# Two-layer trunk: gated short convolution, then chunked gated delta-rule layer

A Trainium2 kernel in Tile, and a series of changes to it. Each change is traced through the code, then its result is given.

Layer 0 feeds an output projection and norm whose result goes to `d_x1` and to the split operands `uh` and `ul`. Layer 1 runs as Python generators ordered by their yields: `gemm` projects and convolves each head, `prep` builds the triangular inverse `E` for four 128-column chunks, `scan` carries the state `S`, and `norm_out` stores its normed result to `d_o`; `sample` does the same for the short sequences. TensorE products of high and low halves accumulate in PSUM, each sum within one bank; VectorE and ScalarE evacuate them, and GpSimd helps to combine the results in SBUF. Tags with one or two slots recycle SBUF and PSUM, and Tile derives the semaphores from the reads and writes. The output projection weights of layer 1 are partly preloaded into `wopB` once `bw2` and `sp` are closed.

## The inputs

The reference program's inputs, by name, type and shape:

~~~text
x_prompt: float32 [1, 1024, 1024]
x_sample: float32 [8, 8, 1024]
state_conv_a: float32 [1, 8, 2, 1024]
state_conv_b: float32 [1, 8, 3, 3072]
state_ssm_b: float32 [1, 8, 8, 128, 128]
c_prompt: float32 [1, 1024]
c_sample: float32 [8, 1024]
w_mod: float32 [2, 1024, 3072]
b_mod: float32 [2, 3072]
ln_g: float32 [2, 1024]
ln_b: float32 [2, 1024]
wa_in: float32 [1, 1024, 4096]
wa_conv: float32 [1, 3, 1024]
wa_out: float32 [1, 1024, 1024]
wb_in: float32 [1, 1024, 4112]
wb_conv: float32 [1, 4, 3072]
wb_a_log: float32 [1, 8]
wb_dt_bias: float32 [1, 8]
wb_norm: float32 [1, 128]
wb_out: float32 [1, 1024, 1024]
~~~

## The kernel

This version passes the check below. Parts that the changes do not touch are left out, as marked.

~~~python
from contextlib import ExitStack
import concourse.bass as bass
import concourse.tile as tile
from concourse import mybir
from concourse._compat import with_exitstack
F32 = mybir.dt.float32
F32R = mybir.dt.float32r
F16 = mybir.dt.float16
BF16 = mybir.dt.bfloat16
I32 = mybir.dt.int32
AF = mybir.ActivationFunctionType
ALU = mybir.AluOpType
PSUM = bass.MemoryType.PSUM
DRAM = bass.MemoryType.DRAM
P = 128
D = 1024
KT = 8
SEQ = 1024
NB = 8
TS = 8
NS = NB * TS
NT = SEQ + NS
H = 8
ALPHA = 4.0 ** 0.25
LN_EPS = 1e-5
NORM_EPS = 1e-6
GROUPS = ((0, 384), (384, 384), (768, 320))
NEG = -1e30
SC = 1024.0
NPRE = 5
DOUBLE = ("qg", "vt", "kt", "att")
HALF = 31.0
LEVELS = (2, 4, 8, 16, 32, 64)
CONSTS = {
    "cons": (("ident", P), ("lev", 64 * len(LEVELS)), ("bsel", NB)),
    "cong": (("tri", P), ("btri", P), ("bones", P), ("ones", P), ("lmask", P), ("lmasks", P), ("m1", P)),
    "conm": (("sel", 16), ("selp", P), ("sels", NS)),
}
def const_width(group):
    return sum(w for _, w in CONSTS[group])
def const_view(t, name):
    for group in CONSTS.values():
        off = 0
        for n, w in group:
            if n == name:
                return t[:, off:off + w]
            off += w
    raise KeyError(name)
def bc(ap, axis, shape):
    return ap.unsqueeze(axis).broadcast_to(shape)
@with_exitstack
def tile_trunk(ctx, tc, I, O):
    nc = tc.nc
    V, A, G, T, SY = nc.vector, nc.scalar, nc.gpsimd, nc.tensor, nc.sync
    cst = ctx.enter_context(tc.tile_pool(name="cst", bufs=1))
    wpool = ctx.enter_context(tc.tile_pool(name="wpool", bufs=2))
    dram = ctx.enter_context(tc.tile_pool(name="dram", bufs=1, space=DRAM))
    uctx = ctx.enter_context(ExitStack())
    upool = uctx.enter_context(tc.tile_pool(name="upool", bufs=1))
    cons = cst.tile([P, const_width("cons")], F32, name="cons")
    ident = const_view(cons, "ident")
    lev = const_view(cons, "lev")
    bsel = const_view(cons, "bsel")
    id16 = cst.tile([P, P], F16, name="id16")
    idsc = cst.tile([P, P], F16, name="idsc")
    m1 = cst.tile([P, P], F16, name="m1")
    d_y = [dram.tile([KT, P, NT], F32, name=f"d_y{l}") for l in range(2)]
    d_x1 = dram.tile([NT, D], F32, name="d_x1")
    d_gate = dram.tile([2, P, D], F32, name="d_gate")
    d_rows = dram.tile([2, 68, P], F32, name="d_rows")
    d_L = dram.tile([17, P, 4 * P], F32, name="d_L")
    d_o = dram.tile([KT, P, NT], F32, name="d_o")
    sh = [cst.tile([P, KT, 9], F32, name=f"sh{l}") for l in range(2)]
    sc = [cst.tile([P, KT, 9], F32, name=f"sc{l}") for l in range(2)]
    bm = cst.tile([P, 2, 24], F32, name="bm")
    lng = cst.tile([P, KT], F32, name="lng")
    lnb = cst.tile([P, KT], F32, name="lnb")
    wac = cst.tile([P, KT, 3], F32, name="wac")
    wbc = cst.tile([P, 24, 4], F32, name="wbc")
    nrm = cst.tile([P, 1], F32, name="nrm")
    uh = [upool.tile([P, KT, w], F32R, name=f"uh{g}") for g, (_, w) in enumerate(GROUPS)]
    ul = [upool.tile([P, KT, w], F32R, name=f"ul{g}") for g, (_, w) in enumerate(GROUPS)]
    def split(hi, lo, src):
        A.activation(hi, src, AF.Copy)
        V.tensor_tensor(lo, src, hi.bitcast(F32), ALU.subtract)
    def load_w(src, m=P):
        wr = wpool.tile([P, KT, P], F32, name="wr", bufs=1)
        wh = wpool.tile([P, KT, P], F32R, name="wh")
        wl = wpool.tile([P, KT, P], F32R, name="wl")
        SY.dma_start(wr[:, :, :m], src)
        split(wh[:, :, :m], wl[:, :, :m], wr[:, :, :m])
        return wh, wl
    def mm_k(ps, wh, wl, g, k, m=P):
        w = GROUPS[g][1]
        s, e = k == 0, k == KT - 1
        T.matmul(ps[:m, :w], lhsT=wh[:, k, :m], rhs=uh[g][:, k, :], start=s, stop=False)
        T.matmul(ps[:m, :w], lhsT=wh[:, k, :m], rhs=ul[g][:, k, :], start=False, stop=False)
        T.matmul(ps[:m, :w], lhsT=wl[:, k, :m], rhs=uh[g][:, k, :], start=False, stop=e)
    def unit(pool, wh, wl, g, m=P):
        ps = pool.tile([P, 512], F32, name="g")
        for k in range(KT):
            mm_k(ps, wh, wl, g, k, m)
        return ps
    def rsqrt(pool, x, n, tag, rows=P):
        y = pool.tile([P, n], F32, name=tag + "y")[:rows]
        t = pool.tile([P, n], F32, name=tag + "t")[:rows]
        V.tensor_scalar(t.bitcast(I32), x.bitcast(I32), 1, None, ALU.logical_shift_right)
        V.tensor_scalar(y.bitcast(I32), t.bitcast(I32), -1, 0x5f3759df, ALU.mult, ALU.add)
        for _ in range(3):
            V.tensor_tensor(t, y, x, ALU.mult)
            V.scalar_tensor_tensor(t, t, -0.5, y, ALU.mult, ALU.mult)
            V.scalar_tensor_tensor(y, t, 1.5, y, ALU.add, ALU.mult)
        return y
    def load_wo(l, k, pool):
        wr = wpool.tile([P, KT, P], F32, name="wr", bufs=1).rearrange("p a b -> p (a b)")
        woh = pool.tile([P, D], F32R, name="woh%d" % k)
        wol = pool.tile([P, D], F32R, name="wol%d" % k)
        SY.dma_start(wr, I["wo"][l, k])
        split(woh, wol, wr)
        return woh, wol
    def out_proj(l, wk, po, wo, gP, gS, finish, nb, ln_in=None):
        ys, pss, xts = {}, {}, {}
        def rows(t):
            return (P if t < KT else NS), t * P
        def load_x(t):
            n, o = rows(t)
            xt = xts[t] = wk.tile([P, D], F32, name="xt", bufs=3 if l else 2)
            src = (I["x_p"][o:o + n] if t < KT else I["x_s"]) if l == 0 else d_x1[o:o + n]
            SY.dma_start(xt[:n], src)
            if l == 1:
                G.tensor_tensor(xt[:n], xt[:n], ln_in[0][:n], ALU.mult)
                G.tensor_tensor(xt[:n], xt[:n], ln_in[1][:n], ALU.add)
        def load_y(t, hf):
            n, o = rows(t)
            yr = wk.tile([P, 4, P], F32, name="yr", bufs=3)
            yh = wk.tile([P, 4, P], F32R, name="yh", bufs=nb)
            yl = wk.tile([P, 4, P], F32R, name="yl", bufs=nb)
            SY.dma_start(yr[:, :, :n], d_y[l][4 * hf:4 * hf + 4, :, o:o + n].rearrange("k p t -> p k t"))
            split(yh[:, :, :n], yl[:, :, :n], yr[:, :, :n])
            ys[t, hf] = yh, yl
        def mm(t, hf, nhs=(0, 1)):
            n, o = rows(t)
            if t not in pss:
                pss[t] = po.tile([P, 2, 512], F32, name="po")
            yh, yl = ys[t, hf]
            for q in range(4):
                k = 4 * hf + q
                for lhs, w, a, b in ((yh, 0, True, False), (yh, 1, False, False), (yl, 0, False, True)):
                    for nh in nhs:
                        T.matmul(pss[t][:n, nh], lhsT=lhs[:, q, :n], rhs=wo[k][w][:, 512 * nh:512 * nh + 512],
                                 start=(k == 0 and a), stop=(k == KT - 1 and b))
        def norm(t):
# ... lines 153 to 155 left out
            st = wk.tile([P, 2, 6], F32, name="st", bufs=2)
            mv = wk.tile([P, 2], F32, name="mv", bufs=2)
            ve = wk.tile([P, 1], F32, name="ve", bufs=2)
            nm = wk.tile([P, 1], F32, name="nm", bufs=2)
            for nh in range(2):
                c = slice(512 * nh, 512 * nh + 512)
                tmp = wk.tile([P, 512], F32, name="tmp", bufs=2)
# ... lines 163 to 197 left out
    with ExitStack() as actx:
        ast = actx.enter_context(tc.tile_pool(name="ast", bufs=1))
        gateP = ast.tile([P, D], F32, name="gateP")
        gateS = ast.tile([P, D], F32, name="gateS")
        sA = ExitStack()
        aw = sA.enter_context(tc.tile_pool(name="aw", bufs=2))
        pa = sA.enter_context(tc.tile_pool(name="pa", bufs=6, space=PSUM))
        st_a = aw.tile([P, KT, NB, 2], F32, name="st_a", bufs=1)
        cap = aw.tile([P, KT, 2], F32, name="cap", bufs=1)
        cas = aw.tile([P, KT, NB, 2], F32, name="cas", bufs=1)
        sM = ExitStack()
        mp = sM.enter_context(tc.tile_pool(name="mod", bufs=2, side="right"))
        pm = sM.enter_context(tc.tile_pool(name="pm", bufs=1, space=PSUM))
        cT = mp.tile([P, KT, 9], F32, name="cT", bufs=1)
        csT = mp.tile([P, KT, 32], F32, name="csT", bufs=1)
# ... lines 213 to 216 left out
        conm = mp.tile([P, const_width("conm")], F32, name="conm", bufs=1)
# ... lines 218 to 221 left out
        def mod_part(l, j):
            ps = pm.tile([P, 512], F32, name="mps")
            for half in range(2):
                wm = mp.tile([P, 4, 512], F32, name="wm", bufs=3)
                SY.dma_start(wm, I["wm"][l, j, :, 4 * half:4 * half + 4, :])
                for q in range(4):
                    T.matmul(ps[32 * q:32 * q + 32, :], lhsT=csT[:, 4 * half + q, :], rhs=wm[:, q, :],
                             start=(half == 0), stop=(half == 1), skip_group_check=True)
            part = mp.tile([P, 512], F32, name="part")
            A.activation(part, ps, AF.Copy)
            return part
        def mod_cols(l, j):
            part = mod_part(l, j)
            ps = pm.tile([P, 4, 16], F32, name="mp2")
            for q in range(4):
                T.matmul(ps[:, q, 0:9], lhsT=part[:, q * P:(q + 1) * P], rhs=const_view(conm, "sel")[:, 0:9], start=True, stop=True)
            for q, dst in ((0, sh[l]), (2, sc[l])):
                b0 = (0 if q == 0 else KT) + 2 * j
                V.tensor_tensor(dst[:, 2 * j:2 * j + 2, :], ps[:, q:q + 2, 0:9],
                                bc(bm[:, l, b0:b0 + 2], 2, [P, 2, 9]), ALU.add)
            V.tensor_scalar(sc[l][:, 2 * j:2 * j + 2, :], sc[l][:, 2 * j:2 * j + 2, :], 1.0, None, ALU.add)
        def mod_gate(l, j, gp, gs):
            part = mod_part(l, 4 + j)
            bg = mp.tile([P, 512], F32, name="bg", bufs=1)
            SY.dma_start(bg, I["b_mod"][l, 2 * D + 512 * j:2 * D + 512 * (j + 1)].partition_broadcast(P))
            c = slice(512 * j, 512 * j + 512)
            ps = pm.tile([P, 512], F32, name="mp2")
            T.matmul(ps, lhsT=const_view(conm, "selp"), rhs=part, start=True, stop=True)
            V.tensor_tensor(gp[:, c], ps, bg, ALU.add)
            ps = pm.tile([P, 512], F32, name="mp2")
            T.matmul(ps[:NS], lhsT=const_view(conm, "sels"), rhs=part, start=True, stop=True)
            V.tensor_tensor(gs[:NS, c], ps[:NS], bg[:NS], ALU.add)
        W0 = []
        first = [[pa.tile([P, 512], F32, name="g") for _ in range(3)] for _ in range(2)]
        for j in range(4):
# ... lines 257 to 259 left out
            for k in (2 * j, 2 * j + 1):
                xr = mp.tile([P, NT], F32, name="xr")
                uf = mp.tile([P, NT], F32, name="uf")
# ... lines 263 to 276 left out
        def chan_a(j, pre=None):
            get = {}
            def gemm(kind, i, g):
                if pre is not None and i < 2:
                    return pre[i][g]
                if i not in get:
                    get[i] = load_w(I["wa"][4 * j + i])
                return unit(pa, get[i][0], get[i][1], g)
            sz = aw.tile([P, NT], F32, name="sz")
            cs = aw.tile([P, NT], F32, name="cs")
            xb = aw.tile([P, 1106], F32, name="xb")
            acc = aw.tile([P, 1104], F32, name="acc", bufs=1)
# ... lines 289 to 325 left out
        g1P = mp.tile([P, NT], F32, name="xr")[:, :D]
        g1S = mp.tile([P, NT], F32, name="uf")[:, :D]
# ... lines 328 to 332 left out
        wop = actx.enter_context(tc.tile_pool(name="wop", bufs=1, side="right"))
# ... lines 334 to 343 left out
        wk = sO.enter_context(tc.tile_pool(name="wkA", bufs=1))
        po = sO.enter_context(tc.tile_pool(name="poA", bufs=3, space=PSUM))
        ptr = sO.enter_context(tc.tile_pool(name="ptr", bufs=2, space=PSUM))
        gp = wk.tile([P, KT, 9], F32, name="gp", bufs=1)
        bp = wk.tile([P, KT, 9], F32, name="bp", bufs=1)
# ... lines 349 to 351 left out
        def finish_a(t, n, o, xh):
            SY.dma_start(d_x1[o:o + n], xh[:n])
            g, off = (t // 3, (t % 3) * P) if t < KT else (2, 2 * P)
            for hf in range(2):
                tp = ptr.tile([P, 512], F32, name="g")
                uf = wk.tile([P, 4, P], F32, name="uf", bufs=2)
# ... lines 358 to 373 left out
    with ExitStack() as bctx:
        gc = bctx.enter_context(tc.tile_pool(name="gc", bufs=1))
        pgb = bctx.enter_context(tc.tile_pool(name="pgb", bufs=2, space=PSUM))
        pt = bctx.enter_context(tc.tile_pool(name="pt", bufs=2, space=PSUM))
        psc = bctx.enter_context(tc.tile_pool(name="psc", bufs=1, space=PSUM))
        st_b = gc.tile([P, 24, NB, 3], F32, name="st_b")
        cbp = gc.tile([P, 24, 3], F32, name="cbp")
        cbs = gc.tile([P, 24, NB, 3], F32, name="cbs")
        SY.dma_start(st_b, I["st_b"])
        beta = gc.tile([P, 68], F32, name="beta")
        neg = gc.tile([P, 68], F32, name="neg")
        ktf = gc.tile([P, 68], F32, name="ktf")
        Gc = gc.tile([P, 2, 68], F32, name="Gc")
        egl = gc.tile([P, 68], F32, name="egl")
        bsc = gc.tile([P, 68], F32, name="bsc")
        bis = gc.tile([P, 68], F32, name="bis")
        sB = ExitStack()
        bw = sB.enter_context(tc.tile_pool(name="bw", bufs=1))
        sB2 = ExitStack()
        bw2 = sB2.enter_context(tc.tile_pool(name="bw2", bufs=1))
        gt = tc.tile_pool(name="gt", bufs=1)
        gtp = gt.__enter__()
        def gates():
            cong = gtp.tile([P, const_width("cong")], F32, name="cong")
            SY.dma_start(cong, I["cong"])
            V.tensor_copy(m1, const_view(cong, "m1"))
            def tmp(name, w=68):
                return gtp.tile([P, w], F32, name=name)
            ba = bw.tile([P, 1152], F32, name="xb", bufs=2)[:16]
            adt = gtp.tile([P, 2, 8], F32, name="adt")
# ... lines 404 to 410 left out
            ps = pt.tile([P, 9, 16], F32, name="t0")
            for c in range(9):
                T.transpose(out=ps[:, c, :], in_=ba[:, c * P:(c + 1) * P], identity=ident[:16, :16])
            X = gtp.tile([P, 2, 68], F32, name="X")
            AD = gtp.tile([P, 2, 68], F32, name="AD")
# ... lines 416 to 440 left out
            ps = pt.tile([P, 2, 68], F32, name="t1")
# ... lines 442 to 449 left out
            pr = pt.tile([P, 2, P], F32, name="t0")
            T.transpose(out=pr[:68, 0], in_=Gc[:, 0], identity=ident)
            T.transpose(out=pr[:68, 1], in_=eg, identity=ident)
            rows = gtp.tile([68, 2, P], F32, name="rows")
# ... lines 454 to 463 left out
            for q in range(17):
                rb = gtp.tile([P, 4, P], F32, name="rb", bufs=2)
# ... lines 466 to 471 left out
                yield 2
        def silu_s(dst, acc):
            av = acc[:, 1024:1112].rearrange("p (b t) -> p b t", t=11)
            A.activation(dst.rearrange("p (b t) -> p b t", t=TS), av[:, :, 3:11], AF.Silu)
        heads = {}
        def gemm():
            for h in range(H):
                p, hp = h // 2, h % 2
                if hp == 0:
                    heads[-1 - p] = (bw2.tile([P, 1, 2, P], F32, name="kqs", bufs=2), bw2.tile([P, P], F32, name="vss", bufs=2))
                kqs, vss = heads[-1 - p]
                hs = slice(64 * hp, 64 * hp + 64)
                kq = [bw.tile([P, 4, 2, P], F32, name="kq%d" % hf, bufs=2) for hf in range(2)]
                vT = [bw2.tile([P, 512], F32, name="vT%d" % hf) for hf in range(2)]
                heads[h] = (kq, vT)
                for w, ci in enumerate((h, 8 + h, 16 + h)):
                    wh, wl = load_w(I["wb"][3 * h + w])
                    xb = bw.tile([P, 1152], F32, name="xb", bufs=2)[:, :1115]
                    acc = bw.tile([P, 1112], F32, name="acc")
                    xsv = xb[:, 1027:].rearrange("p (b t) -> p b t", t=11)
                    G.memset(xb[:, 0:3], 0.0)
                    G.tensor_copy(xsv[:, :, 0:3], st_b[:, ci])
                    for g, (o, n) in enumerate(GROUPS):
                        ps = unit(pgb, wh, wl, g)
                        np_ = min(n, SEQ - o)
                        A.activation(xb[:, 3 + o:3 + o + np_], ps[:, :np_], AF.Copy)
                        if np_ < n:
                            A.activation(xsv[:, :, 3:11], ps[:, np_:n].rearrange("p (b t) -> p b t", t=TS), AF.Copy)
                        if g < 2:
                            yield 7
                    V.tensor_scalar(acc, xb[:, 0:1112], wbc[:, ci, 0:1], None, ALU.mult)
                    for i in (1, 2, 3):
                        for c in (slice(0, 556), slice(556, 1112)):
                            V.scalar_tensor_tensor(acc[:, c], xb[:, c.start + i:c.stop + i], wbc[:, ci, i:i + 1], acc[:, c],
                                                   ALU.mult, ALU.add)
                    G.tensor_copy(cbp[:, ci], xb[:, 1024:1027])
                    G.tensor_copy(cbs[:, ci], xsv[:, :, 8:11])
                    for hf in range(2):
                        a = acc[:, 512 * hf:512 * hf + 512]
                        if w == 2:
                            A.activation(vT[hf], a, AF.Silu)
                        else:
                            A.activation(kq[hf][:, :, 1 - w], a.rearrange("p (c t) -> p c t", t=P), AF.Silu)
                    silu_s(vss[:, hs] if w == 2 else kqs[:, 0, 1 - w, hs], acc)
                    yield 7
                done(("gemm", h))
            SY.dma_start(O["cb_p"], cbp)
            SY.dma_start(O["cb_s"], cbs)
            for h in range(H):
                wh, wl = load_w(I["wb"][24 + h])
                sz = bw.tile([P, 1152], F32, name="xb", bufs=2)
                for g, (o, n) in enumerate(GROUPS):
                    ps = unit(pgb, wh, wl, g)
                    A.activation(sz[:, o:o + n], ps[:, :n], AF.Silu)
                    yield 5
                while not {("norm", h, 0), ("norm", h, 1), ("sample", h // 2)} <= finished:
                    yield 2
                ot = bw.tile([P, 1112], F32, name="acc")[:, :NT]
                SY.dma_start(ot, d_o[h])
                G.tensor_tensor(ot, ot, sz[:, :NT], ALU.mult)
                SY.dma_start(d_y[1][h], ot)
        def transp(src_list, tg, dst=None):
            ps = pt.tile([P, 4, P], F32, name=tg)
            for c, s in enumerate(src_list):
                T.transpose(out=ps[:, c], in_=s, identity=ident)
            return ps
        def sumsq(ps, nu, tag, x):
            sq = bw.tile([P, 4], F32, name=tag)
            for c in range(nu):
                junk = bw.tile([P, P], BF16, name="junk%d" % x)
                A.activation(junk, ps[:, c], AF.Square, accum_out=sq[:, c:c + 1])
            return sq
        def left(t, s):
            return t.rearrange("p c (n two s) -> p (c n) two s", two=2, s=s)[:, :, 0]
        def prep(r, nu, kq, vT, col, Lsrc, eGsrc, levels, x, pool):
            tg = "t%d" % (x % 2)
            three = ((0, 0), (1, 0), (0, 1))
            def new(name, shape=(P, nu, P), dt=F32):
                own = name in ("Lt", "tmp", "AH", "DH", "EH", "Y", "YH", "W")
                nb = 2 if name in DOUBLE and x == 1 else 1
                return (bw2 if own and pool is bw else pool).tile(list(shape), dt, name="%s%d" % (name, x), bufs=nb)
            r.update(nu=nu, col=col, kq=kq, x=x, tg=tg, pool=pool, new=new)
            Lt = new("Lt")
            SY.dma_start(Lt.rearrange("p u t -> p (u t)"), Lsrc)
            qg = new("qg")
            SY.dma_start(qg, eGsrc.partition_broadcast(P))
            if nu == 1:
                gl = new("gl", (P, 2 * NB))
                G.tensor_copy(gl, qg[:, 0].rearrange("p (b t) -> p b t", t=TS)[:, :, TS - 1])
                r["gl"] = gl
            r["qg"] = qg
            ps = transp([kq[:, c, 0] for c in range(nu)], tg)
            sk = sumsq(ps, nu, "sk%d" % x, x)
            yield 1.5
            G.tensor_tensor(qg, kq[:, :, 1], qg, ALU.mult)
            V.tensor_scalar(sk[:, :nu], sk[:, :nu], NORM_EPS, None, ALU.add)
            rk = rsqrt(bw, sk[:, :nu], nu, "rk%d" % x)
            kn = new("tmp")
            V.tensor_tensor(kn, ps[:, :nu], bc(rk, 2, [P, nu, P]), ALU.mult)
            ps = transp(vT, tg)
            vt = new("vt")
            A.activation(vt, ps[:, :nu], AF.Copy)
            r["vt"] = vt
            yield 4
            kt = new("kt")
            G.tensor_tensor(kt, kn, bc(ktf[:, col:col + nu], 2, [P, nu, P]), ALU.mult)
            r["kt"] = kt
            ps = transp([kn[:, c] for c in range(nu)], tg)
            A.activation(kq[:, :, 0], ps[:, :nu], AF.Copy)
            yield 1.5
            AT = new("tmp")
            att = new("att")
            r["att"] = att
            for c0 in range(0, nu, 2):
                m = min(2, nu - c0)
                ps = pt.tile([P, 2, 2, P], F32, name=tg)
                for c in range(c0, c0 + m):
                    T.matmul(ps[:, c - c0].rearrange("p a t -> p (a t)"), lhsT=kq[:, c, 0],
                             rhs=kq[:, c].rearrange("p a t -> p (a t)"), start=True, stop=True)
                    V.scalar_tensor_tensor(AT[:, c], ps[:, c - c0, 0], bsc[:, col + c:col + c + 1], Lt[:, c], ALU.mult, ALU.mult)
                V.tensor_tensor(att[:, c0:c0 + m], ps[:, :m, 1], Lt[:, c0:c0 + m], ALU.mult)
                yield 1.2
            AH = new("AH", (P, 2, nu, P), F16)
            DH = new("DH", (P, 2, nu, P), F16)
            EH = new("EH", (P, 2, nu, P), F16)
            A.activation(AH[:, 0], AT, AF.Copy)
            V.tensor_tensor(AH[:, 1], AT, AH[:, 0], ALU.subtract)
            f = "p a c t -> p (a c) t"
            V.tensor_tensor(EH.rearrange(f), AH.rearrange(f), bc(m1, 1, [P, 2 * nu, P]), ALU.mult)
            V.tensor_tensor(EH[:, 0], EH[:, 0], bc(idsc, 1, [P, nu, P]), ALU.add)
            ps = transp([kq[:, c, 1] for c in range(nu)], tg)
            r["sq"] = sumsq(ps, nu, "sq%d" % x, x)
            yield 2.5
            def flip(src, dst):
                pe = pt.tile([P, 2, 4, P], F16, name=tg)
                for a in range(2):
                    for c in range(nu):
                        T.transpose(out=pe[:, a, c], in_=src[:, a, c], identity=id16)
                A.activation(dst, pe[:, :, :nu], AF.Copy)
            flip(EH, DH)
            yield 1.5
            for s in levels:
                lv = lev[:, 64 * LEVELS.index(s):64 * LEVELS.index(s) + 64]
                ps = pt.tile([P, 4, 64], F32, name=tg)
                for c in range(nu):
                    o = ps[:, c].rearrange("p (n s) -> p n s", s=s)
                    for i, (a, b) in enumerate(three):
                        T.matmul(o, lhsT=AH[:, a, c], rhs=left(DH[:, b, c:c + 1], s), start=i == 0, stop=i == 2)
                Y = new("Y", (P, nu, 64))
                YH = new("YH", (P, 2, nu, 64), F16)
                V.tensor_tensor(Y, ps[:, :nu], bc(lv, 1, [P, nu, 64]), ALU.mult)
                A.activation(YH[:, 0], Y, AF.Copy)
                V.tensor_tensor(YH[:, 1], Y, YH[:, 0], ALU.subtract)
                yield 1.8
                ps = pt.tile([P, 4, 64], F32, name=tg)
                if s < 64:
                    for c in range(nu):
                        for i, (b, a) in enumerate(three):
                            T.matmul(ps[:, c], lhsT=EH[:, a, c], rhs=YH[:, b, c], start=i == 0, stop=i == 2)
                    W = new("W", (P, 2, nu, 64), F16)
                    A.activation(W[:, 0], ps[:, :nu], AF.Copy, scale=-1.0 / SC)
                    V.scalar_tensor_tensor(W[:, 1], ps[:, :nu], -1.0 / SC, W[:, 0], ALU.mult, ALU.subtract)
                    for a in range(2):
                        dl = left(DH[:, a], s)
                        V.tensor_tensor(dl, dl, W[:, a].rearrange("p c (n s) -> p (c n) s", s=s), ALU.add)
                    yield 1.8
                    flip(DH, EH)
                    yield 0.8
                else:
                    E = new("E")
                    G.tensor_tensor(E, EH[:, 0], EH[:, 1], ALU.add)
                    for c in range(nu):
                        for i, (b, a) in enumerate(three):
                            T.matmul(ps[:64, c], lhsT=YH[:, b, c], rhs=EH[:, a, c, 64:], start=i == 0, stop=i == 2)
                    A.activation(E[:64, :, 64:], ps[:64, :nu], AF.Copy, scale=-1.0 / SC)
            if levels[-1] < 64:
                E = new("E")
                G.tensor_tensor(E, EH[:, 0], EH[:, 1], ALU.add)
            r["E"] = E
            yield 1.5
        def norm_out(r, ops, store):
            nu, x = r["nu"], r["x"]
            so = sumsq(ops, nu, "so%d" % x, x)
            V.tensor_scalar(so[:, :nu], so[:, :nu], 1.0 / P, NORM_EPS * NORM_EPS * P, ALU.mult, ALU.add)
            V.scalar_tensor_tensor(so[:, :nu], r["sq"][:, :nu], NORM_EPS * P, so[:, :nu], ALU.mult, ALU.add)
            yield 1
            f = rsqrt(bw, so[:, :nu], nu, "f%d" % x)
            os_ = r["qg"]
            V.tensor_tensor(os_, ops[:, :nu], bc(f, 2, [P, nu, P]), ALU.mult)
            yield 3
            ps = transp([os_[:, c] for c in range(nu)], r["tg"])
            oT = r["kt"] if nu > 1 else r["qg"]
            A.activation(oT, ps[:, :nu], AF.Copy, scale=nrm)
            store(oT)
        def scan(h, hf, r):
            ops = psc.tile([P, 4, P], F32, name="o")
            col = r["col"]
            S = heads.get(("S", h))
            for c in range(4):
                ps = psc.tile([P, 4, P], F32, name="s")
                if S is None:
                    R = r["vt"][:, c]
                else:
                    T.matmul(ps[:, 0], lhsT=r["kq"][:, c, 0], rhs=S, start=True, stop=True)
                    R = bw.tile([P, P], F32, name="R", bufs=2)
                    V.scalar_tensor_tensor(R, ps[:, 0], neg[:, col + c:col + c + 1], r["vt"][:, c], ALU.mult, ALU.add)
                    yield 0.8
                T.matmul(ps[:, 1], lhsT=r["E"][:, c], rhs=R, start=True, stop=True)
                vn = bw.tile([P, P], F32, name="vn", bufs=2)
                V.tensor_scalar(vn, ps[:, 1], bis[:, col + c:col + c + 1], None, ALU.mult)
                yield 0.8
                T.matmul(ps[:, 2], lhsT=r["kt"][:, c], rhs=vn, start=True, stop=True)
                Sn = bw.tile([P, P], F32, name="S", bufs=2)
                if S is None:
                    V.tensor_copy(Sn, ps[:, 2])
                else:
                    V.scalar_tensor_tensor(Sn, S, egl[:, col + c:col + c + 1], ps[:, 2], ALU.mult, ALU.add)
                    T.matmul(ops[:, c], lhsT=r["qg"][:, c], rhs=S, start=True, stop=False)
                T.matmul(ops[:, c], lhsT=r["att"][:, c], rhs=vn, start=S is None, stop=True)
                S = Sn
                yield 0.8
            heads["S", h] = S
            if hf == 1:
                SY.dma_start(O["s_p"][h], S)
            done(("scan", h, hf))
            yield from norm_out(r, ops, lambda oT: SY.dma_start(d_o[h, :, 512 * hf:512 * hf + 512], oT.rearrange("p u t -> p (u t)")))
            done(("norm", h, hf))
        def sample(p):
            kqs, vss = heads[-1 - p]
            r = {}
            def load_s0(hp):
                s0 = sp.tile([P, NB, P], F32, name="S0")
                SY.dma_start(s0, I["s0"][:, 2 * p + hp].rearrange("b k v -> k b v"))
                return s0
            yield from prep(r, 1, kqs, [vss], 64 + p, d_L[16, :, p * P:(p + 1) * P], d_rows[1, 64 + p:65 + p, :], (2, 4), 2, sp)
            col, tg = r["col"], r["tg"]
            x = sp.tile([P, 4, P], F32, name="vx")[:, :2].rearrange("p a (h t) -> p a h t", h=2)
            G.tensor_copy(x[:, 0].rearrange("p h t -> p (h t)"), kqs[:, 0, 0])
            G.tensor_copy(x[:, 1].rearrange("p h t -> p (h t)"), r["qg"][:, 0])
            kS = pt.tile([P, 2, 2, NS], F32, name=tg)
            for hp in range(2):
                s0 = load_s0(hp)
                for b in range(NB):
                    ts = slice(b * TS, b * TS + TS)
                    T.matmul(kS[:, :, hp, ts], lhsT=s0[:, b], rhs=x[:, :, hp, ts], start=True, stop=True)
                yield 3
            ks = sp.tile([P, 4, P], F32, name="vx")[:, :2]
            A.activation(ks, kS.rearrange("p a h t -> p a (h t)"), AF.Copy)
            yield 2
            tp = pt.tile([P, 4, P], F32, name=tg)
            T.transpose(out=tp[:, 0], in_=ks[:, 0], identity=ident)
            R = sp.tile([P, P], F32, name="Rs")
            V.scalar_tensor_tensor(R, tp[:, 0], neg[:, col:col + 1], r["vt"][:, 0], ALU.mult, ALU.add)
            T.matmul(tp[:, 1], lhsT=r["E"][:, 0], rhs=R, start=True, stop=True)
            vn = sp.tile([P, P], F32, name="Rs")
            V.tensor_scalar(vn, tp[:, 1], bis[:, col:col + 1], None, ALU.mult)
            yield 2
            T.matmul(tp[:, 2], lhsT=ks[:, 1], rhs=ident, start=True, stop=False)
            T.matmul(tp[:, 2], lhsT=r["att"][:, 0], rhs=vn, start=False, stop=True)
            ops = r["new"]("os")
            A.activation(ops, tp[:, 2:3], AF.Copy)
            def store(oT):
                for hp in range(2):
                    SY.dma_start(d_o[2 * p + hp, :, SEQ:NT], oT[:, 0, 64 * hp:64 * hp + 64])
            yield from norm_out(r, ops, store)
            done(("sample", p))
            for hp in range(2):
                s0 = load_s0(hp)
                G.tensor_tensor(s0, s0, bc(r["gl"][:, NB * hp:NB * hp + NB], 2, [P, NB, P]), ALU.mult)
                rr = slice(64 * hp, 64 * hp + 64)
                for bb in range(2):
                    vx = sp.tile([P, 4, P], F32, name="vx")
                    V.tensor_tensor(vx[rr], bc(vn[rr], 1, [64, 4, P]), bc(bsel[rr, 4 * bb:4 * bb + 4], 2, [64, 4, P]), ALU.mult)
                    ps = pt.tile([P, 4, P], F32, name=tg)
                    T.matmul(ps.rearrange("p b v -> p (b v)"), lhsT=r["kt"][rr, 0],
                             rhs=vx[rr].rearrange("p b v -> p (b v)"), start=True, stop=True)
                    V.tensor_tensor(s0[:, 4 * bb:4 * bb + 4], s0[:, 4 * bb:4 * bb + 4], ps, ALU.add)
                    yield 3
                SY.dma_start(O["s_s"][:, 2 * p + hp].rearrange("b k v -> k b v"), s0)
            done(("sampled", p))
# ... lines 752 to 756 left out
        def start(gen, t):
            order[0] += 1
            streams.append([t, order[0], gen])
        def when(keys, make, delay=0.0):
            waiting.append((set(keys), make, delay))
        def done(key):
            finished.add(key)
            for w in list(waiting):
                if w[0] <= finished:
                    waiting.remove(w)
                    start(w[1](), now[0] + w[2])
        def prep_half(h, hf):
            kq, vT = heads[h]
            r = heads[h, hf] = {}
            u0 = 8 * h + 4 * hf
            yield from prep(r, 4, kq[hf], [vT[hf][:, c * P:(c + 1) * P] for c in range(4)], u0,
                            d_L[2 * h + hf], d_rows[1, u0:u0 + 4, :], LEVELS, hf, bw)
            done(("prep", h, hf))
        for _ in (g0 := gates()):
# ... lines 776 to 778 left out
        for h in range(H):
            for hf in range(2):
                when([("gemm", h)] + ([("prep", h - 1, hf)] if h else []), lambda h=h, hf=hf: prep_half(h, hf), HALF * hf)
                when([("prep", h, hf)] + ([("scan", h, 0)] if hf else ([("scan", h - 1, 1)] if h else [])),
                     lambda h=h, hf=hf: scan(h, hf, heads[h, hf]))
            if h % 2:
                when([("gemm", h), ("scan", h - 1, 0)], lambda h=h: sample(h // 2), 10.0)
        sp = None
        octx = ctx.enter_context(ExitStack())
        wo = []
        def early_wo():
            sB2.close()
            wop = octx.enter_context(tc.tile_pool(name="wopB", bufs=1, side="right"))
            for k in range(NPRE):
                wo.append(load_wo(1, k, wop))
                yield 2
        when([("prep", H - 1, 0), ("prep", H - 1, 1), ("sampled", H // 2 - 1)], early_wo)
        while streams:
            streams.sort(key=lambda v: (v[0], v[1]))
            cur = streams[0]
            now[0] = cur[0]
            try:
                dt_ = next(cur[2])
                cur[0] += dt_
            except StopIteration:
                streams.remove(cur)
                if cur[2] is g0:
                    gt.__exit__(None, None, None)
                    sp = sB2.enter_context(tc.tile_pool(name="sp", bufs=1))
        sB.close()
    uctx.close()
    with ExitStack() as fctx:
        wk = fctx.enter_context(tc.tile_pool(name="wkB", bufs=1))
        po = fctx.enter_context(tc.tile_pool(name="poB", bufs=4, space=PSUM))
        for k in range(NPRE, KT):
            wo.append(load_wo(1, k, wk))
        gP = wk.tile([P, D], F32, name="gP")
        gS = wk.tile([P, D], F32, name="gS")
# ... lines 817 to 819 left out
        for n in ("ln_g", "ln_b"):
            for l in range(2):
                t = wk.tile([P, D], F32, name="%s%d" % (n, l))
                SY.dma_start(t, I[n][l].partition_broadcast(P))
                lnv.append(t)
        def finish_b(t, n, o, xh):
            G.tensor_tensor(xh[:n], xh[:n], lnv[1][:n], ALU.mult)
            V.tensor_tensor(xh[:n], xh[:n], lnv[3][:n], ALU.add)
            SY.dma_start(O["y_p"][o:o + n] if t < KT else O["y_s"], xh[:n])
        out_proj(1, wk, po, wo, gP, gS, finish_b, 6, (lnv[0], lnv[2]))
_OUT = (("y_p", (SEQ, D)), ("y_s", (NS, D)), ("ca_p", (P, KT, 2)), ("cb_p", (P, 24, 3)), ("s_p", (H, P, P)),
        ("ca_s", (P, KT, NB, 2)), ("cb_s", (P, 24, NB, 3)), ("s_s", (NB, H, P, P)))
def constants(np):
    i = np.arange(P)
# ... lines 834 to 836 left out
    for s in LEVELS:
        jj = np.arange(64)
        j = ((jj // s) * 2 * s + jj % s)[None, :]
        lev.append(((r // (2 * s) == j // (2 * s)) & ((r // s) % 2 == 1)) / SC)
    v = {
        "ident": r == q,
        "lev": np.concatenate(lev, 1),
        "bsel": ((r % NS) // TS) == np.arange(NB)[None, :],
        "tri": r <= q,
        "btri": (r <= q) & same,
# ... lines 847 to 857 left out
def kernel(**inputs):
# ... lines 859 to 862 left out
    def cols(w, order=None):
        n = w.shape[-1] // P
        t = w.reshape(KT, P, n, P)
        if order is not None:
            t = t[:, :, order]
        return np.ascontiguousarray(t.transpose(2, 1, 0, 3))
# ... lines 869 to 902 left out
    I = {k: nc.dram_tensor(f"in_{k}_dram", v.shape, mybir.dt.from_np(v.dtype), kind="ExternalInput").ap() for k, v in arr.items()}
    O = {k: nc.dram_tensor(f"out_{i}_dram", s, F32, kind="ExternalOutput").ap() for i, (k, s) in enumerate(_OUT)}
# ... lines 905 to 919 left out
~~~

## The check

Each version is built for the chip and then run in the instruction-level simulator with its race detector on. The run must end, and the outputs must be finite and agree with the reference within bounds. A version can fail by a data race (a PSUM bank conflict among them), a semaphore race, a deadlock, NaN or inf, wrong values, a read of memory that it has not written, or a refusal by the build. The simulator fills memory that was never written with NaN and refuses most reads of bytes that still belong to an earlier tile. Tile gives a tile its slot at its first write; tiles of one tag take their slots in the order in which the code first writes them, while other ready work may be reordered; a deadlock over slots is found when the kernel is built.

## Change 1, to the kernel above

~~~diff
--- before.py
+++ after.py
@@ -27,6 +27,7 @@
 GROUPS = ((0, 384), (384, 384), (768, 320))
 NEG = -1e30
 SC = 1024.0
+MARK = None
 NPRE = 5
 DOUBLE = ("qg", "vt", "kt", "att")
 HALF = 31.0
@@ -613,10 +614,10 @@
             for s in levels:
                 lv = lev[:, 64 * LEVELS.index(s):64 * LEVELS.index(s) + 64]
                 ps = pt.tile([P, 4, 64], F32, name=tg)
-                for c in range(nu):
-                    o = ps[:, c].rearrange("p (n s) -> p n s", s=s)
-                    for i, (a, b) in enumerate(three):
-                        T.matmul(o, lhsT=AH[:, a, c], rhs=left(DH[:, b, c:c + 1], s), start=i == 0, stop=i == 2)
+                for i, (a, b) in enumerate(three):
+                    for c in range(nu):
+                        T.matmul(ps[:, c].rearrange("p (n s) -> p n s", s=s), lhsT=AH[:, a, c], rhs=left(DH[:, b, c:c + 1], s),
+                                 start=i == 0, stop=i == 2, skip_group_check=True)
                 Y = new("Y", (P, nu, 64))
                 YH = new("YH", (P, 2, nu, 64), F16)
                 V.tensor_tensor(Y, ps[:, :nu], bc(lv, 1, [P, nu, 64]), ALU.mult)
@@ -625,9 +626,9 @@
                 yield 1.8
                 ps = pt.tile([P, 4, 64], F32, name=tg)
                 if s < 64:
-                    for c in range(nu):
-                        for i, (b, a) in enumerate(three):
-                            T.matmul(ps[:, c], lhsT=EH[:, a, c], rhs=YH[:, b, c], start=i == 0, stop=i == 2)
+                    for i, (b, a) in enumerate(three):
+                        for c in range(nu):
+                            T.matmul(ps[:, c], lhsT=EH[:, a, c], rhs=YH[:, b, c], start=i == 0, stop=i == 2, skip_group_check=True)
                     W = new("W", (P, 2, nu, 64), F16)
                     A.activation(W[:, 0], ps[:, :nu], AF.Copy, scale=-1.0 / SC)
                     V.scalar_tensor_tensor(W[:, 1], ps[:, :nu], -1.0 / SC, W[:, 0], ALU.mult, ALU.subtract)
@@ -640,9 +641,9 @@
                 else:
                     E = new("E")
                     G.tensor_tensor(E, EH[:, 0], EH[:, 1], ALU.add)
-                    for c in range(nu):
-                        for i, (b, a) in enumerate(three):
-                            T.matmul(ps[:64, c], lhsT=YH[:, b, c], rhs=EH[:, a, c, 64:], start=i == 0, stop=i == 2)
+                    for i, (b, a) in enumerate(three):
+                        for c in range(nu):
+                            T.matmul(ps[:64, c], lhsT=YH[:, b, c], rhs=EH[:, a, c, 64:], start=i == 0, stop=i == 2, skip_group_check=True)
                     A.activation(E[:64, :, 64:], ps[:64, :nu], AF.Copy, scale=-1.0 / SC)
             if levels[-1] < 64:
                 E = new("E")
@@ -797,6 +798,8 @@
             streams.sort(key=lambda v: (v[0], v[1]))
             cur = streams[0]
             now[0] = cur[0]
+            if MARK:
+                MARK(cur[2], nc)
             try:
                 dt_ = next(cur[2])
                 cur[0] += dt_
~~~

The three product loops over `ps` in `prep` now run the `three` pairs outermost and the chunks `c` innermost, with `skip_group_check=True`, and an unset `MARK` hook is added. Two things are to be checked: whether each chunk's columns of `ps` still accumulate all three products given where `start` is set, and whether the `MARK` test leaves the instructions emitted by the stream loop unchanged.

`ps` is `pt.tile([P, 4, 64], F32, name=tg)`, 1024 bytes per partition, so with `nu` 4 all four chunks lie in one 2 KiB bank on the same partitions. The new nest issues pair (0, 0) with `start=i == 0` for `c` 0, 1, 2, 3, then the second pair for every chunk, then the third. The Trainium skill's PSUM page states that a starting matmul clears the written bits of the whole bank over the quadrants it writes, not those of its own columns alone.

After `c` 3 has started, only its 64 columns have their bits set. The second pair overwrites chunks 0, 1 and 2, and the third adds to that. `AH[:, 0]` times `DH[:, 0]`, the main product, is gone from them. The two loops on `EH` and `YH` lose theirs by the same order, and `skip_group_check=True` leaves `start` as it was.

`MARK = None` makes `if MARK:` false, so the stream loop emits nothing new. `E` is wrong in three chunks of each half, and `scan` carries it into `d_o` and `O["s_p"]`; `sample`, with `nu` 1, keeps its sums.

Verdict: it gives wrong values.

Result: the version gave wrong values.

~~~text
output 0 (1, 1024, 1024): relative error 2.907e-01 (under 2e-2 is asked for); farthest at (0, 200, 584): -0.8318450450897217 for -6.522665023803711
output 1 (8, 8, 1024): relative error 9.311e-07 (under 2e-2 is asked for); farthest at (2, 4, 18): 2.0968053340911865 for 2.0968141555786133
output 2 (1, 1, 2, 1024): relative error 7.236e-07 (under 2e-2 is asked for); farthest at (0, 0, 0, 909): 6.4452667236328125 for 6.445256233215332
output 3 (1, 1, 3, 3072): relative error 4.678e-07 (under 2e-2 is asked for); farthest at (0, 0, 0, 2205): 2.468471050262451 for 2.468473196029663
output 4 (1, 1, 8, 128, 128): relative error 3.288e+00 (under 2e-2 is asked for); farthest at (0, 0, 1, 112, 16): 13.44898796081543 for 1.0192433595657349
[cut]
~~~

## Change 2, to the kernel above

~~~diff
--- before.py
+++ after.py
@@ -631,9 +631,8 @@
                     W = new("W", (P, 2, nu, 64), F16)
                     A.activation(W[:, 0], ps[:, :nu], AF.Copy, scale=-1.0 / SC)
                     V.scalar_tensor_tensor(W[:, 1], ps[:, :nu], -1.0 / SC, W[:, 0], ALU.mult, ALU.subtract)
-                    for a in range(2):
-                        dl = left(DH[:, a], s)
-                        V.tensor_tensor(dl, dl, W[:, a].rearrange("p c (n s) -> p (c n) s", s=s), ALU.add)
+                    dl = left(DH.rearrange(f), s)
+                    V.tensor_tensor(dl, dl, W.rearrange("p a c (n s) -> p (a c n) s", s=s), ALU.add)
                     yield 1.8
                     flip(DH, EH)
                     yield 0.8
~~~

The two per-half additions of `W` into the left blocks of `DH` become one addition over both halves. Two things are to be checked: whether `left(DH.rearrange(f), s)` and the rearranged `W` pair the same half, chunk and block element by element, and whether the single in-place addition is ordered after both writes of `W` and before `flip(DH, EH)` reads `DH`.

`f` is `"p a c t -> p (a c) t"`, so `DH.rearrange(f)` lists half 0's chunks, then half 1's. `left` splits each 128 columns into n = 64/s pairs of blocks and keeps the first of each pair: row (a·nu + c)·n + k is `DH[:, a, c]` from column 2sk, s wide. `W` as `"p a c (n s) -> p (a c n) s"` puts `W[:, a, c]` from column sk in that same row. Both are 2·nu·64/s rows of s, 512 elements for `nu` 4, so each element meets the partner it had in the per-half form.

`A.activation` writes `W[:, 0]`, and `V.scalar_tensor_tensor` writes `W[:, 1]` from it. The addition reads both halves, and Tile orders it after both writes. Its input and output name the same elements of `DH`, so no sum feeds another. The earlier matmuls that read `DH` already stand behind it through `ps`, `Y`, `YH` and `W`. The transposes in `flip(DH, EH)` read `DH[:, a, c]`, which the addition writes, and come later in the code, so they wait for it.

Verdict: it passes the check.

Result: the version passed the check.

## Change 3, to the kernel above

This one passes the check and is taken as given; a later change starts from it.

~~~diff
--- before.py
+++ after.py
@@ -545,11 +545,10 @@
             return t.rearrange("p c (n two s) -> p (c n) two s", two=2, s=s)[:, :, 0]
         def prep(r, nu, kq, vT, col, Lsrc, eGsrc, levels, x, pool):
             tg = "t%d" % (x % 2)
-            three = ((0, 0), (1, 0), (0, 1))
+            three = ((0, 0), (0, 1), (1, 0))
             def new(name, shape=(P, nu, P), dt=F32):
                 own = name in ("Lt", "tmp", "AH", "DH", "EH", "Y", "YH", "W")
-                nb = 2 if name in DOUBLE and x == 1 else 1
-                return (bw2 if own and pool is bw else pool).tile(list(shape), dt, name="%s%d" % (name, x), bufs=nb)
+                return (bw2 if own and pool is bw else pool).tile(list(shape), dt, name="%s%d" % (name, x))
             r.update(nu=nu, col=col, kq=kq, x=x, tg=tg, pool=pool, new=new)
             Lt = new("Lt")
             SY.dma_start(Lt.rearrange("p u t -> p (u t)"), Lsrc)
@@ -626,7 +625,7 @@
                 ps = pt.tile([P, 4, 64], F32, name=tg)
                 if s < 64:
                     for c in range(nu):
-                        for i, (b, a) in enumerate(three):
+                        for i, (a, b) in enumerate(three):
                             T.matmul(ps[:, c], lhsT=EH[:, a, c], rhs=YH[:, b, c], start=i == 0, stop=i == 2)
                     W = new("W", (P, 2, nu, 64), F16)
                     A.activation(W[:, 0], ps[:, :nu], AF.Copy, scale=-1.0 / SC)
~~~

## Change 4, on top of change 3

~~~diff
--- before.py
+++ after.py
@@ -27,9 +27,7 @@
 GROUPS = ((0, 384), (384, 384), (768, 320))
 NEG = -1e30
 SC = 1024.0
-NPRE = 5
-DOUBLE = ("qg", "vt", "kt", "att")
-HALF = 31.0
+HALF = 0.0
 LEVELS = (2, 4, 8, 16, 32, 64)
 CONSTS = {
     "cons": (("ident", P), ("lev", 64 * len(LEVELS)), ("bsel", NB)),
@@ -501,9 +499,7 @@
                             yield 7
                     V.tensor_scalar(acc, xb[:, 0:1112], wbc[:, ci, 0:1], None, ALU.mult)
                     for i in (1, 2, 3):
-                        for c in (slice(0, 556), slice(556, 1112)):
-                            V.scalar_tensor_tensor(acc[:, c], xb[:, c.start + i:c.stop + i], wbc[:, ci, i:i + 1], acc[:, c],
-                                                   ALU.mult, ALU.add)
+                        V.scalar_tensor_tensor(acc, xb[:, i:i + 1112], wbc[:, ci, i:i + 1], acc, ALU.mult, ALU.add)
                     G.tensor_copy(cbp[:, ci], xb[:, 1024:1027])
                     G.tensor_copy(cbs[:, ci], xsv[:, :, 8:11])
                     for hf in range(2):
@@ -630,9 +626,8 @@
                     W = new("W", (P, 2, nu, 64), F16)
                     A.activation(W[:, 0], ps[:, :nu], AF.Copy, scale=-1.0 / SC)
                     V.scalar_tensor_tensor(W[:, 1], ps[:, :nu], -1.0 / SC, W[:, 0], ALU.mult, ALU.subtract)
-                    for a in range(2):
-                        dl = left(DH[:, a], s)
-                        V.tensor_tensor(dl, dl, W[:, a].rearrange("p c (n s) -> p (c n) s", s=s), ALU.add)
+                    dl = left(DH.rearrange(f), s)
+                    V.tensor_tensor(dl, dl, W.rearrange("p a c (n s) -> p (a c n) s", s=s), ALU.add)
                     yield 1.8
                     flip(DH, EH)
                     yield 0.8
@@ -659,7 +654,7 @@
             V.tensor_tensor(os_, ops[:, :nu], bc(f, 2, [P, nu, P]), ALU.mult)
             yield 3
             ps = transp([os_[:, c] for c in range(nu)], r["tg"])
-            oT = r["kt"] if nu > 1 else r["qg"]
+            oT = r["new"]("os")
             A.activation(oT, ps[:, :nu], AF.Copy, scale=nrm)
             store(oT)
         def scan(h, hf, r):
@@ -698,10 +693,11 @@
         def sample(p):
             kqs, vss = heads[-1 - p]
             r = {}
-            def load_s0(hp):
-                s0 = sp.tile([P, NB, P], F32, name="S0")
+            S0 = []
+            for hp in range(2):
+                s0 = sp.tile([P, NB, P], F32, name="S0%d" % hp)
                 SY.dma_start(s0, I["s0"][:, 2 * p + hp].rearrange("b k v -> k b v"))
-                return s0
+                S0.append(s0)
             yield from prep(r, 1, kqs, [vss], 64 + p, d_L[16, :, p * P:(p + 1) * P], d_rows[1, 64 + p:65 + p, :], (2, 4), 2, sp)
             col, tg = r["col"], r["tg"]
             x = sp.tile([P, 4, P], F32, name="vx")[:, :2].rearrange("p a (h t) -> p a h t", h=2)
@@ -709,14 +705,15 @@
             G.tensor_copy(x[:, 1].rearrange("p h t -> p (h t)"), r["qg"][:, 0])
             kS = pt.tile([P, 2, 2, NS], F32, name=tg)
             for hp in range(2):
-                s0 = load_s0(hp)
                 for b in range(NB):
                     ts = slice(b * TS, b * TS + TS)
-                    T.matmul(kS[:, :, hp, ts], lhsT=s0[:, b], rhs=x[:, :, hp, ts], start=True, stop=True)
-                yield 3
+                    T.matmul(kS[:, :, hp, ts], lhsT=S0[hp][:, b], rhs=x[:, :, hp, ts], start=True, stop=True)
             ks = sp.tile([P, 4, P], F32, name="vx")[:, :2]
             A.activation(ks, kS.rearrange("p a h t -> p a (h t)"), AF.Copy)
-            yield 2
+            for hp in range(2):
+                gl = bc(r["gl"][:, NB * hp:NB * hp + NB], 2, [P, NB, P])
+                G.tensor_tensor(S0[hp], S0[hp], gl, ALU.mult)
+            yield 4
             tp = pt.tile([P, 4, P], F32, name=tg)
             T.transpose(out=tp[:, 0], in_=ks[:, 0], identity=ident)
             R = sp.tile([P, P], F32, name="Rs")
@@ -734,19 +731,18 @@
                     SY.dma_start(d_o[2 * p + hp, :, SEQ:NT], oT[:, 0, 64 * hp:64 * hp + 64])
             yield from norm_out(r, ops, store)
             done(("sample", p))
-            for hp in range(2):
-                s0 = load_s0(hp)
-                G.tensor_tensor(s0, s0, bc(r["gl"][:, NB * hp:NB * hp + NB], 2, [P, NB, P]), ALU.mult)
-                rr = slice(64 * hp, 64 * hp + 64)
-                for bb in range(2):
-                    vx = sp.tile([P, 4, P], F32, name="vx")
-                    V.tensor_tensor(vx[rr], bc(vn[rr], 1, [64, 4, P]), bc(bsel[rr, 4 * bb:4 * bb + 4], 2, [64, 4, P]), ALU.mult)
+            for bb in range(2):
+                vx = sp.tile([P, 4, P], F32, name="vx")
+                V.tensor_tensor(vx, bc(vn, 1, [P, 4, P]), bc(bsel[:, 4 * bb:4 * bb + 4], 2, [P, 4, P]), ALU.mult)
+                for hp in range(2):
                     ps = pt.tile([P, 4, P], F32, name=tg)
+                    rr = slice(64 * hp, 64 * hp + 64)
                     T.matmul(ps.rearrange("p b v -> p (b v)"), lhsT=r["kt"][rr, 0],
                              rhs=vx[rr].rearrange("p b v -> p (b v)"), start=True, stop=True)
-                    V.tensor_tensor(s0[:, 4 * bb:4 * bb + 4], s0[:, 4 * bb:4 * bb + 4], ps, ALU.add)
-                    yield 3
-                SY.dma_start(O["s_s"][:, 2 * p + hp].rearrange("b k v -> k b v"), s0)
+                    V.tensor_tensor(S0[hp][:, 4 * bb:4 * bb + 4], S0[hp][:, 4 * bb:4 * bb + 4], ps, ALU.add)
+                    yield 2
+            for hp in range(2):
+                SY.dma_start(O["s_s"][:, 2 * p + hp].rearrange("b k v -> k b v"), S0[hp])
             done(("sampled", p))
         streams = []
         finished = set()
@@ -788,7 +784,7 @@
         def early_wo():
             sB2.close()
             wop = octx.enter_context(tc.tile_pool(name="wopB", bufs=1, side="right"))
-            for k in range(NPRE):
+            for k in range(6):
                 wo.append(load_wo(1, k, wop))
                 yield 2
         when([("prep", H - 1, 0), ("prep", H - 1, 1), ("sampled", H // 2 - 1)], early_wo)
@@ -809,7 +805,7 @@
     with ExitStack() as fctx:
         wk = fctx.enter_context(tc.tile_pool(name="wkB", bufs=1))
         po = fctx.enter_context(tc.tile_pool(name="poB", bufs=4, space=PSUM))
-        for k in range(NPRE, KT):
+        for k in range(6, KT):
             wo.append(load_wo(1, k, wk))
         gP = wk.tile([P, D], F32, name="gP")
         gS = wk.tile([P, D], F32, name="gS")
~~~

The change sets `HALF` to zero, merges instructions on `acc` and `DH`, keeps both `S0` tiles resident in `sample`, writes `oT` to a new `os` tile, and preloads six `wo` blocks. Two things are to be checked: whether the `S0` scaling by `gl` follows every `kS` matmul that reads the unscaled state, and whether the added `S0`, `os` and `wopB` tiles fit and get slots without deadlock.

`sample` places sixteen `kS` matmuls, `lhsT=S0[hp][:, b]`, before `G.tensor_tensor(S0[hp], S0[hp], gl, ALU.mult)`. Tile holds that in-place write until those reads have finished, and the `ps` additions and the store to `O["s_s"]` follow it, so `kS` sees the unscaled state.

Per partition, the printed tiles of `cst`, `wpool`, `upool`, `gc` and `bw`, with `os0` and `os1`, take 157.4 KiB. `bw2` adds 33 and `sp`, with two 4 KiB states, 16.8: 207.2 of the roughly 208 that the Trainium skill's SBUF page gives. `sB2.close()` returns those two before `wopB` takes 6 × 8 = 48; `os` is outside `own`, so it stays in `bw`.

`HALF` 0.0 starts both halves at `("gemm", h)`. `prep` yields 38.7, the scans 8.8 and 9.6, `norm_out` 4: 61.1, against 9 × 7 = 63 until the next head. Each half's single-slot tiles have their last readers in the code before the next head's tiles. `sample` yields 40.5 and recurs every 126. In `os2`, `oT` needs `os_`, whose multiplication is the last read of `ops`.

Verdict: it passes the check.

Result: the version passed the check.

## Change 5, on top of change 4

~~~diff
--- before.py
+++ after.py
@@ -635,8 +635,8 @@
                     E = new("E")
                     G.tensor_tensor(E, EH[:, 0], EH[:, 1], ALU.add)
                     for c in range(nu):
-                        for i, (b, a) in enumerate(three):
-                            T.matmul(ps[:64, c], lhsT=YH[:, b, c], rhs=EH[:, a, c, 64:], start=i == 0, stop=i == 2)
+                        for i, (a, b) in enumerate(three):
+                            T.matmul(ps[:64, c], lhsT=YH[:, a, c], rhs=EH[:, b, c, 64:], start=i == 0, stop=i == 2)
                     A.activation(E[:64, :, 64:], ps[:64, :nu], AF.Copy, scale=-1.0 / SC)
             if levels[-1] < 64:
                 E = new("E")
@@ -650,7 +650,7 @@
             V.scalar_tensor_tensor(so[:, :nu], r["sq"][:, :nu], NORM_EPS * P, so[:, :nu], ALU.mult, ALU.add)
             yield 1
             f = rsqrt(bw, so[:, :nu], nu, "f%d" % x)
-            os_ = r["qg"]
+            os_ = r["new"]("tmp" if nu == 1 else "os")
             V.tensor_tensor(os_, ops[:, :nu], bc(f, 2, [P, nu, P]), ALU.mult)
             yield 3
             ps = transp([os_[:, c] for c in range(nu)], r["tg"])
~~~

`norm_out` now writes `os_` to a new `tmp` or `os` tile instead of `qg`, and the `s == 64` loop swaps its index names. Two things are to be checked: whether `os_`, `oT` and `ops` can share their single-slot tags with each earlier tile's last read ahead of the next first write, and whether the swapped loop still sums the same three products.

For `nu` 4, `os_` and `oT` are successive tiles of `os0` or `os1`, with one slot per tag. `os_` is read only by the four transposes in `transp`, and `A.activation(oT, ps[:, :nu], AF.Copy, scale=nrm)` reads their result, so the data that `oT` needs exist only once `os_` has had its last read. The DMA in `store` then reads `oT` and needs no further slot. The next head's `os_` comes later in the code by a whole `prep` of 38.7. The tag lies in `bw`, which `early_wo` leaves open.

For `nu` 1, `os_` takes `tmp2` in `sp`; its earlier tile `AT` is last read by the subtraction into `AH[:, 1]`. `ops` and `oT` share `os2`: the last read of `ops` is the multiplication that writes `os_`, and `oT` is reached through the transposes of `os_`. Every slot wait points at earlier work, so no circle forms.

In the `s == 64` loop the first element of a pair selects `YH` and the second `EH`, with `(b, a)` as with `(a, b)`. Products 00, 01 and 10 enter `ps[:64, c]` in the same order.

Verdict: it passes the check.

Result: the version passed the check.
